# A change to a kernel

A Trainium2 kernel in Tile. Each change is traced through the code before it is run; then its result is given, and at the end why.

## The inputs

From the reference program:

~~~python
D_MODEL = 1024
BATCH = 1
SEQ = 2048
DEPTH = 2
N_MEM = 256
N_MIXERS = 2
N_A = (DEPTH + 1) // 2
N_B = DEPTH // 2
MIX_WIDTH = D_MODEL
MEM_HEADS = 4
MEM_HEAD_DIM = MIX_WIDTH // 4 // MEM_HEADS
MEM_WIDTH = MEM_HEADS * MEM_HEAD_DIM
MIXER_WIDTH = MIX_WIDTH - MEM_WIDTH
GLA_HEADS = 4
GLA_DV = MIXER_WIDTH // GLA_HEADS
GLA_DK = GLA_DV // 2
GLA_HK = GLA_HEADS * GLA_DK
GLA_GATE_RANK = 16
GLA_GATE_TAU = 16.0
GLA_CHUNK = 64
GLA_IN = 2 * GLA_HK + MIXER_WIDTH + GLA_GATE_RANK + MEM_WIDTH + MIX_WIDTH
DIL_GROUPS = ((128, 1), (512, 4), (2048, 16))
DIL_HEADS = 6
DIL_HEAD_DIM = MIXER_WIDTH // DIL_HEADS
DIL_IN = len(DIL_GROUPS) * 3 * MIXER_WIDTH + MEM_WIDTH + MIX_WIDTH
ROPE_THETA = 500000.0
ROPE_DIM = DIL_HEAD_DIM // 4
NORM_EPS = 1e-6
kernel_name = "hybrid_gla_dilated_memxattn"
_drawn_inputs = setup_inputs
def setup_inputs(seed: int = 0) -> dict:
    key = jax.random.key(seed)
    ks = jax.random.split(key, 16)
    f32 = jnp.float32
    nrm = lambda k, shape, scale: jax.random.normal(k, shape, f32) * scale
    return {
        "x": nrm(ks[0], (BATCH, SEQ, D_MODEL), 1.0),
        "mem": nrm(ks[1], (BATCH, N_MEM, D_MODEL), 1.0),
        "mem_norm_w": 1.0 + nrm(ks[2], (D_MODEL,), 0.02),
        "norm_w": 1.0 + nrm(ks[3], (DEPTH, D_MODEL), 0.02),
        "w_memkv": nrm(ks[4], (DEPTH, D_MODEL, 2 * MEM_WIDTH), D_MODEL ** -0.5),
        "w_out": nrm(ks[5], (DEPTH, MIX_WIDTH, D_MODEL), MIX_WIDTH ** -0.5),
        "w_in_a": nrm(ks[6], (N_A, D_MODEL, GLA_IN), D_MODEL ** -0.5),
        "w_gate_up": nrm(ks[7], (N_A, GLA_GATE_RANK, GLA_HK), GLA_GATE_RANK ** -0.5),
        "b_gate": nrm(ks[8], (N_A, GLA_HK), 0.1),
        "gla_norm_w": 1.0 + nrm(ks[9], (N_A, GLA_DV), 0.02),
        "w_in_b": nrm(ks[10], (N_B, D_MODEL, DIL_IN), D_MODEL ** -0.5),
        "final_norm_w": 1.0 + nrm(ks[11], (D_MODEL,), 0.02),
    }
def setup_inputs(seed=0):
    import zlib
    import numpy as np
    out = dict(_drawn_inputs(seed))
    spreads = {}
    factors = {'mem_norm_w': 8.0,
     'norm_w': 3.057,
     'b_gate': 2.872,
     'gla_norm_w': 5.984,
     'final_norm_w': 2.829}
    for name, (base, spread) in spreads.items():
        noise = np.random.default_rng([zlib.crc32(name.encode()), seed]).standard_normal(out[name].shape)
        drawn = base * np.exp(spread * noise) if base else spread * noise
        out[name] = __import__('jax').numpy.asarray(drawn.astype(out[name].dtype))
    for name, factor in factors.items():
        out[name] = (out[name] * factor).astype(out[name].dtype)
    return out
~~~

## The kernel

This version passes the check below. Parts that the changes do not touch are left out, as marked.

~~~python
import math
from contextlib import ExitStack
import concourse.bass as bass
import concourse.tile as tile
from concourse import mybir
F32 = mybir.dt.float32
F32R = mybir.dt.float32r
F16 = mybir.dt.float16
BF16 = mybir.dt.bfloat16
I32 = mybir.dt.int32
AF = mybir.ActivationFunctionType
ALU = mybir.AluOpType
AX = mybir.AxisListType
P = 128
T = 2048
D = 1024
KT = 8
NB = 16
EPS = 1e-6
HA = 4
DK = 96
DV = 192
NMEM = 256
SQ = 2.0 ** -16
SP = 2.0 ** 14
NEG = -3.0e38
GROUPS = ((1, 16), (4, 4), (16, 1))
SWAP = [(i + 16) % 32 for i in range(32)]
def trunk(ctx, tc, a, out):
    nc = tc.nc
    PE, V, A, G, SY = nc.tensor, nc.vector, nc.scalar, nc.gpsimd, nc.sync
    uid = [0]
    def tl(pool, shape, dt, tag):
        uid[0] += 1
        return pool.tile(shape, dt, name=f"{tag}_{uid[0]}", tag=tag)
    def pool(name, bufs=1, side="left", space=None):
        kw = {"space": space} if space is not None else {"side": side}
        return tc.tile_pool(name=name, bufs=bufs, **kw)
    PS = bass.MemoryType.PSUM
# ... lines 40 to 43 left out
    dram = ctx.enter_context(pool("dram", 1, space=bass.MemoryType.DRAM))
    cp = ctx.enter_context(pool("const", 1))
    sp = ctx.enter_context(pool("small", 4))
    stg = ctx.enter_context(pool("stg", 1))
    def bank(p_):
        return tl(p_, [P, 512], F32, p_.name)
    def cload(name, shape, dt=F32, src=None):
        t = tl(cp, shape, dt, name)
        SY.dma_start(t, a[name] if src is None else src)
        return t
# ... lines 54 to 60 left out
    G.memset(one1, 1.0)
    def bcast_row(ap, n):
        return bass.AP(tensor=ap.tensor, offset=ap.offset, ap=[[0, P], [1, n]])
    def pow2(dst_s, dst_inv, src, lo, target):
        e = tl(sp, [P, 1], F32, "p2e")
        V.tensor_scalar(out=e, in0=src, scalar1=lo, scalar2=None, op0=ALU.max)
        V.tensor_scalar(out=e.bitcast(I32), in0=e.bitcast(I32), scalar1=0x7F800000,
                        scalar2=None, op0=ALU.bitwise_and)
        V.tensor_scalar(out=dst_inv, in0=e, scalar1=1.0 / target, scalar2=None, op0=ALU.mult)
        V.reciprocal(dst_s, dst_inv)
    def colsum(src):
        t = bank(ps_tr)
        PE.matmul(t[:, 0:1], ones, src, start=True, stop=True)
        return t[:, 0:1]
    def load_w(wt, srcs, n, invh, staging, tag):
        raw = tl(staging, [P, KT, n], F32, tag) if n <= 256 else tl(staging, [P, KT * 400], F32, tag)[:, :KT * n].rearrange("p (k n) -> p k n", k=KT)
        for c0, ap in srcs:
            m = ap.shape[1]
            v = ap.rearrange("(k p) n -> p k n", p=P)
            for k0 in (0, 4):
                SY.dma_start(raw[:, k0:k0 + 4, c0:c0 + m], v[:, k0:k0 + 4, :])
        rm = tl(sp, [P, 1], F32, "rm")
        V.tensor_reduce(out=rm, in_=raw.rearrange("p k n -> p (k n)"), axis=AX.X,
                        op=ALU.max, apply_absolute_value=True)
        tot = colsum(rm)
        s = tl(sp, [P, 1], F32, "ws")
        inv = tl(cp, [P, 1], F32, f"winv{uid[0]}")
        pow2(s, inv, tot, 2.0 ** -20, 2.0 ** 13)
        A.activation(out=wt[:, 0], in_=raw, func=AF.Copy, scale=s)
        V.scalar_tensor_tensor(out=wt[:, 1], in0=raw, scalar=s, in1=wt[:, 0],
                               op0=ALU.mult, op1=ALU.subtract)
        if invh is not None:
            V.tensor_tensor(out=inv, in0=inv, in1=invh, op=ALU.mult)
        return inv
    def load_w256(ap, invh, wpool, spool=None):
        wt = tl(wpool, [P, 2, KT, 256], F16, "w")
        return wt, load_w(wt, [(0, ap)], 256, invh, spool or stg, "stg")
    def rstd_of(ss, n, dim):
        t = tl(sp, [P, n], F32, f"rs{n}")
        A.activation(out=t, in_=ss, func=AF.Ln, scale=1.0 / dim, bias=eps)
        A.activation(out=t, in_=t, func=AF.Exp, scale=-0.5)
        return t
    def rowss(x, junkp):
        j = tl(junkp, [P, D], BF16, "e")
        ss = tl(sp, [P, 1], F32, "ss")
        A.activation(out=j, in_=x, func=AF.Square, accum_out=ss)
        return ss
    def split_T(src, n, emit):
        for k0 in range(0, n, 4):
            k1 = min(k0 + 4, n)
            t = bank(ps_tr)
            for k in range(k0, k1):
                PE.transpose(t[:, (k - k0) * P:(k - k0 + 1) * P], src[:, k * P:(k + 1) * P], ident)
            emit(k0, k1, t[:, :(k1 - k0) * P])
    def mm3(o, sh, sl, mh, ml, first, last):
        PE.matmul(o, sh, mh, start=first, stop=False)
        PE.matmul(o, sh, ml, start=False, stop=False)
        PE.matmul(o, sl, mh, start=False, stop=last)
    def proj(o, hT, wt, c0, n):
        for k in range(KT):
            mm3(o, hT[:, 0, k, :], hT[:, 1, k, :], wt[:, 0, k, c0:c0 + n], wt[:, 1, k, c0:c0 + n],
                k == 0, k == KT - 1)
    def mem_kv(i, memT, kt_, vm, spools):
        wk = tl(spools[0], [P, KT, 256], F32, "stg")
        SY.dma_start(wk, a["w_memkv"][i, :, 0:256].rearrange("(k p) n -> p k n", p=P))
# ... lines 126 to 138 left out
        V.tensor_copy(vm.rearrange("p a b -> p (a b)"), t)
    def mem_attn(kt_, vm, qm, om, wk, tg):
        qmT = tl(wk, [P, 256], F32, tg[0])
        def emit(k0, k1, t):
            V.tensor_copy(qmT, t)
        split_T(qm, 2, emit)
        den = tl(sp, [P, 4], F32, "mden")
        mx = tl(sp, [P, 4], F32, "mmx")
        ps = []
        for hh in range(2):
            s = bank(ps_g)
            for pr in range(2):
                PE.matmul(s[:, pr * 256:(pr + 1) * 256], qmT[hh * 64:(hh + 1) * 64, pr * P:(pr + 1) * P],
                          kt_[hh * 64:(hh + 1) * 64, pr, :], start=True, stop=True)
            m2 = mx[:, hh * 2:hh * 2 + 2]
            V.tensor_reduce(out=m2, in_=s.rearrange("p (a b) -> p a b", a=2), axis=AX.X, op=ALU.max)
            V.tensor_scalar(out=m2, in0=m2, scalar1=-0.125, scalar2=None, op0=ALU.mult)
            p_ = tl(wk, [P, 512], F32, tg[1 + hh])
            ps.append(p_)
            for pr in range(2):
                j = pr * 2 + hh
                A.activation(out=p_[:, pr * 256:(pr + 1) * 256], in_=s[:, pr * 256:(pr + 1) * 256],
                             func=AF.Exp, scale=0.125, bias=m2[:, pr:pr + 1], accum_out=den[:, j:j + 1])
        o = bank(ps_g)
        for hh in range(2):
            def emit2(k0, k1, t, hh=hh):
                A.activation(out=ps[hh], in_=t, func=AF.Copy)
            split_T(ps[hh], 4, emit2)
            pt = ps[hh]
            for pr in range(2):
                j = pr * 2 + hh
                for m in range(2):
                    PE.matmul(o[:, j * 64:(j + 1) * 64], pt[:, (pr * 2 + m) * P:(pr * 2 + m + 1) * P],
                              vm[:, m, j * 64:(j + 1) * 64], start=m == 0, stop=m == 1)
        V.reciprocal(den, den)
        for j in range(4):
            V.tensor_scalar(out=om[:, j * 64:(j + 1) * 64], in0=o[:, j * 64:(j + 1) * 64],
                            scalar1=den[:, j:j + 1], scalar2=None, op0=ALU.mult)
    def silu(ps, n, inv, neg, dst, wk):
        e = tl(wk, [P, 512], F32, "e")
        for c0 in range(0, n, 512 if len(inv) == 1 else 256):
            j = c0 // 256
            w = min(n, 512) if len(inv) == 1 else 256
            V.tensor_scalar(out=e[:, c0:c0 + w], in0=ps[:, c0:c0 + w], scalar1=neg[j], scalar2=87.0,
                            op0=ALU.mult, op1=ALU.min)
        A.activation(out=e[:, :n], in_=e[:, :n], func=AF.Exp)
        A.activation(out=e[:, :n], in_=e[:, :n], func=AF.Ln, bias=one1)
        A.activation(out=e[:, :n], in_=e[:, :n], func=AF.Exp, scale=-1.0)
        for c0 in range(0, n, 512 if len(inv) == 1 else 256):
            j = c0 // 256
            w = min(n, 512) if len(inv) == 1 else 256
            V.scalar_tensor_tensor(out=dst[:, c0:c0 + w], in0=ps[:, c0:c0 + w], scalar=inv[j],
                                   in1=e[:, c0:c0 + w], op0=ALU.mult, op1=ALU.mult)
    def neg_of(inv):
        t = tl(cp, [P, 1], F32, f"neg{uid[0]}")
        V.tensor_scalar(out=t, in0=inv, scalar1=-1.0, scalar2=None, op0=ALU.mult)
        return t
    x, w_in_a, w_in_b = a["x"], a["w_in_a"], a["w_in_b"]
    hT_d = [tl(dram, [P, 2, KT, P], F16, f"hTd{b}") for b in range(NB)]
    og_d = [tl(dram, [P, 768], F32, f"ogd{b}") for b in range(NB)]
    x1_d = tl(dram, [T, D], F32, "x1d")
    o_d = [[tl(dram, [P, T], F32, f"od{h}_{g}") for g in range(3)] for h in range(6)]
    st_d = [tl(dram, [2, 3, T], F32, f"std{h}") for h in range(6)]
    f_d = [tl(dram, [3, T], F32, f"fd{h}") for h in range(6)]
    kv_d = tl(dram, [2, P, 512], F32, "kvd")
    br_d = [tl(dram, [P, T], F32, f"brd{k}") for k in range(KT)]
    pa_ctx = ctx.enter_context(ExitStack())
    ca = pa_ctx.enter_context(pool("ca", 1))
    wp = pa_ctx.enter_context(pool("wpa", 5))
    sga = pa_ctx.enter_context(pool("sga", 1))
    KT0 = tl(ca, [P, 2, NMEM], F32, "KT0")
    V0 = tl(ca, [P, 2, 256], F32, "V0")
    def norm_w_scaled(i, p_):
        nwb = tl(p_, [P, D], F32, f"nwb{i}")
        SY.dma_start(nwb, bcast_row(a["norm_w"][i], D))
        m = tl(sp, [P, 1], F32, "rm")
        V.tensor_reduce(out=m, in_=nwb, axis=AX.X, op=ALU.max, apply_absolute_value=True)
        s = tl(sp, [P, 1], F32, "ws")
        inv = tl(cp, [P, 1], F32, f"invh{i}")
        pow2(s, inv, m, 2.0 ** -20, 2.0 ** 9)
        V.tensor_scalar(out=nwb, in0=nwb, scalar1=s, scalar2=None, op0=ALU.mult)
        return nwb, inv
    with ExitStack() as c1:
        k0 = c1.enter_context(pool("k0", 1, "right"))
        w1 = c1.enter_context(pool("w1", 1, "right"))
        s1 = c1.enter_context(pool("s1", 1, "right"))
        k1 = c1.enter_context(pool("k1", 2, "right"))
        k2 = c1.enter_context(pool("k2", 1, "right"))
        def load_x(b):
            xt = tl(k1, [P, D], F32, "x")
            SY.dma_start(xt, x[b * P:(b + 1) * P, :])
            return xt
        xts = {0: load_x(0)}
        nw0, invh0 = norm_w_scaled(0, k0)
        def lw1(cols):
            n = sum(c[1] for c in cols)
            wt = tl(w1, [P, 2, KT, n], F16, f"w1_{cols[0][0]}")
            srcs, o = [], 0
            for c0, m in cols:
                srcs.append((o, w_in_a[:, c0:c0 + m]))
                o += m
            return wt, load_w(wt, srcs, n, invh0, s1, "s1")
        wv0, iv0 = lw1([(768, 384), (1536, 16)])
        wv1, iv1 = lw1([(1152, 384)])
        wk_, ik = lw1([(384, 384)])
        wq_, iq = lw1([(0, 384)])
        iqs = tl(cp, [P, 1], F32, "iqs")
        V.tensor_scalar(out=iqs, in0=iq, scalar1=DK ** -0.5, scalar2=None, op0=ALU.mult)
        wgu = tl(k0, [17, 384], F32, "wgu")
        SY.dma_start(wgu[0:16, :], a["w_gate_up"])
        SY.dma_start(wgu[16:17, :], a["b_gate"])
        gnw = tl(ca, [P, DV], F32, "gnw")
        SY.dma_start(gnw, bcast_row(a["gla_norm_w"][0], DV))
        tri = tl(k0, [P, P], F32, "tri")
# ... lines 253 to 260 left out
        for i in range(2):
            t = tl(k0, [P, 512], F32, f"AT{i}")
            G.memset(t, 0.0)
            ATs.append(t)
        S = tl(k1, [DK, HA, DV], F32, "S")
        G.memset(S, 0.0)
        def ga(b):
            xt = xts.pop(b)
            if b + 1 < NB:
                xts[b + 1] = load_x(b + 1)
            r = rstd_of(rowss(xt, k2), 1, D)
            V.scalar_tensor_tensor(out=xt, in0=xt, scalar=r, in1=nw0, op0=ALU.mult, op1=ALU.mult)
            hT = tl(k1, [P, 2, KT, P], F16, "hT")
            def emit(k0, k1_, t):
                hi = hT[:, 0, k0:k1_, :].rearrange("p k n -> p (k n)")
                A.activation(out=hi, in_=t, func=AF.Copy)
                V.tensor_tensor(out=hT[:, 1, k0:k1_, :].rearrange("p k n -> p (k n)"), in0=t, in1=hi,
                                op=ALU.subtract)
            split_T(xt, KT, emit)
            SY.dma_start(hT_d[b], hT)
            return hT
        def pre(b, hT):
            v = tl(k1, [P, 768], F32, "v")
            p0 = bank(ps_mm)
            proj(p0[:, :400], hT, wv0, 0, 400)
            gl = tl(k2, [P, 16], F32, "gl")
            V.tensor_scalar(out=gl, in0=p0[:, 384:400], scalar1=iv0, scalar2=None, op0=ALU.mult)
            A.activation(out=v[:, 0:384], in_=p0[:, :384], func=AF.Copy, scale=iv0)
            t = bank(ps_tr)
            PE.transpose(t[:16, :P], gl, ident)
            glT = tl(k2, [32, P], F32, "glT")
            G.memset(glT, 1.0)
            V.tensor_copy(glT[0:16, :], t[:16, :P])
            z = bank(ps_g)
            PE.matmul(z[:, :384], glT[0:17, :], wgu, start=True, stop=True)
            la = tl(k2, [P, 384], F32, "la")
            A.activation(out=la, in_=z[:, :384], func=AF.Abs)
            A.activation(out=la, in_=la, func=AF.Exp, scale=-1.0)
            A.activation(out=la, in_=la, func=AF.Ln, bias=one1)
            V.scalar_tensor_tensor(out=la, in0=z[:, :384], scalar=0.0, in1=la, op0=ALU.min,
                                   op1=ALU.subtract)
            bb = bank(ps_g)
            PE.matmul(bb[:, :384], tri, la, start=True, stop=True)
            eb = tl(k1, [P, 384], F32, "eb")
            enb = tl(k1, [P, 384], F32, "enb")
            elb = tl(k1, [P, 384], F32, "elb")
            A.activation(out=enb, in_=bb[:, :384], func=AF.Exp, scale=-1.0)
            A.activation(out=eb, in_=bb[:, :384], func=AF.Exp)
            br = bank(ps_g)
            PE.matmul(br[:, :384], rev, la, start=True, stop=True)
            A.activation(out=elb, in_=br[:, :384], func=AF.Exp)
            dc = bank(ps_g)
            for h in range(HA):
                PE.matmul(dc[:DK, 2 * h:2 * h + 2], la[:, h * DK:(h + 1) * DK], ind, start=True, stop=True)
            dec = tl(k1, [DK, 8], F32, "dec")
            A.activation(out=dec, in_=dc[:DK, 0:8], func=AF.Exp)
            p1 = bank(ps_mm)
            proj(p1[:, :384], hT, wv1, 0, 384)
            A.activation(out=v[:, 384:768], in_=p1[:, :384], func=AF.Copy, scale=iv1)
            p2 = bank(ps_mm)
            proj(p2[:, :384], hT, wk_, 0, 384)
            V.scalar_tensor_tensor(out=enb, in0=p2[:, :384], scalar=ik, in1=enb, op0=ALU.mult, op1=ALU.mult)
            V.scalar_tensor_tensor(out=elb, in0=p2[:, :384], scalar=ik, in1=elb, op0=ALU.mult, op1=ALU.mult)
            p3 = bank(ps_mm)
            proj(p3[:, :384], hT, wq_, 0, 384)
            V.scalar_tensor_tensor(out=eb, in0=p3[:, :384], scalar=iqs, in1=eb, op0=ALU.mult, op1=ALU.mult)
            return v, eb, enb, elb, dec
        def gla(b, r, S):
            v, eb, enb, elb, dec = r
            qT = tl(k1, [DK, 512], F32, "qT")
            kT = tl(k1, [DK, 512], F32, "kT")
            for src, dst, on_act in ((enb, kT, True), (eb, qT, False)):
                t = bank(ps_tr)
                for h in range(HA):
                    PE.transpose(t[:DK, h * P:(h + 1) * P], src[:, h * DK:(h + 1) * DK], ident)
                if on_act:
                    A.activation(out=dst, in_=t[:DK, :], func=AF.Copy)
                else:
                    V.tensor_copy(dst, t[:DK, :])
            am = bank(ps_g)
            for h in range(HA):
                PE.matmul(am[:, h * P:(h + 1) * P], kT[:, h * P:(h + 1) * P], qT[:, h * P:(h + 1) * P],
                          start=True, stop=True)
            AT = ATs[b % 2]
            V.copy_predicated(AT.rearrange("p (h i) -> p h i", h=HA),
                              cmask.unsqueeze(1).to_broadcast([P, HA, P]),
                              am.rearrange("p (h i) -> p h i", h=HA))
            Ss = [S]
            for c in range(2):
                Sn = tl(k1, [DK, HA, DV], F32, "S")
                for hp in range(2):
                    t = bank(ps_g)
                    for hh in range(2):
                        h = hp * 2 + hh
                        PE.matmul(t[:DK, hh * DV:(hh + 1) * DV], elb[c * 64:(c + 1) * 64, h * DK:(h + 1) * DK],
                                  v[c * 64:(c + 1) * 64, h * DV:(h + 1) * DV], start=True, stop=True)
                    for hh in range(2):
                        h = hp * 2 + hh
                        V.scalar_tensor_tensor(out=Sn[:, h, :], in0=Ss[-1][:, h, :],
                                               scalar=dec[:, 2 * h + c:2 * h + c + 1],
                                               in1=t[:DK, hh * DV:(hh + 1) * DV], op0=ALU.mult, op1=ALU.add)
                Ss.append(Sn)
                if c == 0:
                    ob = [bank(ps_o), bank(ps_o)]
                    for h in range(HA):
                        o = ob[h // 2][:, (h % 2) * DV:(h % 2 + 1) * DV]
                        PE.matmul(o, AT[:, h * P:(h + 1) * P], v[:, h * DV:(h + 1) * DV], start=True, stop=False)
                        for cc in range(2):
                            PE.matmul(o[cc * 64:(cc + 1) * 64, :],
                                      qT[:, h * P + cc * 64:h * P + (cc + 1) * 64], Ss[cc][:, h, :],
                                      start=False, stop=True)
            ss = tl(sp, [P, 4], F32, "ss4")
            oj = tl(k2, [P, DV], BF16, "oj")
            for h in range(HA):
                A.activation(out=oj, in_=ob[h // 2][:, (h % 2) * DV:(h % 2 + 1) * DV], func=AF.Square,
                             accum_out=ss[:, h:h + 1])
            r4 = rstd_of(ss, 4, DV)
            og = tl(k1, [P, 768], F32, "og")
            for h in range(HA):
                V.scalar_tensor_tensor(out=og[:, h * DV:(h + 1) * DV],
                                       in0=ob[h // 2][:, (h % 2) * DV:(h % 2 + 1) * DV],
                                       scalar=r4[:, h:h + 1], in1=gnw, op0=ALU.mult, op1=ALU.mult)
            SY.dma_start(og_d[b], og)
            return Ss[-1]
        pres = {0: pre(0, ga(0))}
        hT1 = ga(1)
        w2 = []
        wo = []
        for b in range(NB):
            S = gla(b, pres.pop(b), S)
            if b + 1 < NB:
                hTn = ga(b + 2) if b + 2 < NB else None
                pres[b + 1] = pre(b + 1, hT1)
                hT1 = hTn
            if b == 1:
                big = tl(s1, [P, KT * 400], F32, "s1")
                memT = big[:, 0:2048].rearrange("p (k n) -> p k n", k=KT)
                mnw = big[:, 2048:3072]
                SY.dma_start(mnw, bcast_row(a["mem_norm_w"], D))
                for m in range(2):
                    mt = tl(k1, [P, D], F32, "x")
                    SY.dma_start(mt, a["mem"][m * P:(m + 1) * P, :])
                    r = rstd_of(rowss(mt, k2), 1, D)
                    V.scalar_tensor_tensor(out=mt, in0=mt, scalar=r, in1=mnw, op0=ALU.mult, op1=ALU.mult)
                    def emit(k0_, k1_, t, m=m):
                        V.tensor_copy(memT[:, k0_:k1_, m * P:(m + 1) * P], t.rearrange("p (k n) -> p k n", n=P))
                    split_T(mt, KT, emit)
                mem_kv(0, memT, KT0, V0, (stg, sga))
                tk = tl(k2, [P, 2, 256], F32, "e")
                tv = tl(k2, [P, 2, 256], F32, "e2")
                mem_kv(1, memT, tk, tv, (stg, sga))
                SY.dma_start(kv_d[0], tk.rearrange("p a b -> p (a b)"))
                SY.dma_start(kv_d[1], tv.rearrange("p a b -> p (a b)"))
# ... lines 414 to 419 left out
    with ExitStack() as c2:
        wo_p = c2.enter_context(pool("wo", 1, "right"))
        k1 = c2.enter_context(pool("a2k1", 2, "right"))
        k2 = c2.enter_context(pool("a2k2", 1, "right"))
# ... lines 424 to 435 left out
        V.tensor_reduce(out=rm, in_=V0.rearrange("p a b -> p (a b)"), axis=AX.X, op=ALU.max,
                        apply_absolute_value=True)
        tot = colsum(rm)
        V.tensor_reduce(out=bmix, in_=gnw, axis=AX.X, op=ALU.max, apply_absolute_value=True)
        V.tensor_scalar(out=bmix, in0=bmix, scalar1=14.0, scalar2=None, op0=ALU.mult)
        V.tensor_tensor(out=bmix, in0=tot, in1=bmix, op=ALU.max)
        def a2_q(b):
# ... lines 443 to 450 left out
            return hT, om
        def a2_gate(hT):
            sg = tl(k1, [P, D], F32, "sg")
            for gh in range(2):
# ... lines 455 to 467 left out
            return sg, st, cj
        def a2_branch(b, om, sg, st):
            og = tl(k2, [P, 768], F32, "og")
            SY.dma_start(og, og_d[b])
# ... lines 472 to 476 left out
            def emit(k0, k1_, t):
                hi = bT[:, 0, k0:k1_, :].rearrange("p k n -> p (k n)")
                A.activation(out=hi, in_=t, func=AF.Copy)
                V.tensor_tensor(out=bT[:, 1, k0:k1_, :].rearrange("p k n -> p (k n)"), in0=t, in1=hi,
                                op=ALU.subtract)
# ... lines 482 to 503 left out
        hT, om = a2_q(0)
# ... lines 505 to 514 left out
    def vblk(t, g, j):
        nph, nb = GROUPS[g]
        return t.rearrange("p (l f) -> p f l", f=nph)[:, j // nb, (j % nb) * P:(j % nb + 1) * P]
    def perm(t, g):
        return t if g == 0 else t.rearrange("p (l f) -> p f l", f=GROUPS[g][0])
    def gdst(t, g, c):
        if g == 0:
            return t[:, c * 512:(c + 1) * 512]
        f = GROUPS[g][0]
        n = 512 // f
        return t.rearrange("p (f l) -> p f l", f=f)[:, :, c * n:(c + 1) * n]
    cb = ctx.enter_context(pool("cb", 1))
    masks = {}
    for nm, n in (("mw", 256), ("mf", P)):
        masks[nm] = tl(cb, [P, n], F32, nm)
        SY.dma_start(masks[nm], a[nm])
    KT1 = tl(cb, [P, 2, NMEM], F32, "KT1")
    SY.dma_start(KT1.rearrange("p a b -> p (a b)"), kv_d[0])
    V1 = tl(cb, [P, 2, 256], F32, "V1")
    SY.dma_start(V1.rearrange("p a b -> p (a b)"), kv_d[1])
    rope = tl(cb, [64, T], F32, "rope")
    SY.dma_start(rope, a["rope"])
    c3 = ctx.enter_context(ExitStack())
    gk = c3.enter_context(pool("gk", 1))
    bk = c3.enter_context(pool("bk", 2))
    wp = c3.enter_context(pool("wpb", 4))
    c4 = c3.enter_context(ExitStack())
    vp = c4.enter_context(pool("vp", 3))
    qp = c4.enter_context(pool("qp", 2))
    fsc = {}
    def wbase(u):
        return u[1] * 2304 + u[0] * 256
    def load_qk(u):
        base = wbase(u)
        wq, iq = load_w256(w_in_b[:, base:base + 256], invh1, wp)
        wk, ik = load_w256(w_in_b[:, base + 768:base + 1024], invh1, wp)
        sc = tl(cp, [P, 1], F32, f"sc{u}")
        V.tensor_scalar(out=sc, in0=iq, scalar1=ik, scalar2=(128.0 ** -0.5) / (SQ * SQ), op0=ALU.mult,
                        op1=ALU.mult)
        return wq, wk, sc, neg_of(sc)
# ... lines 555 to 558 left out
        V.tensor_scalar(out=f, in0=iv, scalar1=1.0 / (SQ * SP), scalar2=None, op0=ALU.mult)
# ... lines 560 to 580 left out
    def proj_qk(u, i, w_):
        g = u[1]
        qk = []
        for w, nm in ((w_[0], "q"), (w_[1], "k")):
            dst = tl(qp, [P, 2, T], F16, nm)
            qk.append(dst)
            for c in range(4):
                cs = slice(c * 512, (c + 1) * 512)
                t = bank(ps_mm)
                for k in range(KT):
                    mm3(t, w[:, 0, k, i * P:(i + 1) * P], w[:, 1, k, i * P:(i + 1) * P],
                        h2T[:, 0, k, cs], h2T[:, 1, k, cs], k == 0, k == KT - 1)
                sh = tl(bk, [64, 512], F32, "sh")
                V.stream_shuffle(sh[32:64, :], t[0:32, :], SWAP)
                G.tensor_tensor(out=sh[32:64, :], in0=sh[32:64, :], in1=rope[32:64, cs], op=ALU.mult)
                V.tensor_tensor(out=t[0:32, :], in0=t[0:32, :], in1=rope[0:32, cs], op=ALU.mult)
                V.tensor_tensor(out=t[0:32, :], in0=t[0:32, :], in1=sh[32:64, :], op=ALU.add)
                hi = gdst(dst[:, 0, :], g, c)
                A.activation(out=hi, in_=perm(t, g), func=AF.Copy, scale=SQ)
                V.scalar_tensor_tensor(out=gdst(dst[:, 1, :], g, c), in0=perm(t, g), scalar=SQ, in1=hi,
                                       op0=ALU.mult, op1=ALU.subtract)
        return qk
    def attend(u, i, qk, vts, w_):
        hp, g = u
        sc, nsc = w_[2], w_[3]
        nph, nb = GROUPS[g]
        h = hp * 2 + i
        q, k_ = qk
        st = tl(sp, [P, 32], F32, "st")
# ... lines 610 to 674 left out
    def gate_unit(hp, w_):
        wg, ig = w_
        ng = neg_of(ig)
        nm = tl(gk, [32, 3, P], F32, "nm")
        dn = tl(gk, [32, 3, P], F32, "dn")
        for i in range(2):
            for s_, t in ((0, nm), (1, dn)):
                SY.dma_start(t[i * 16:(i + 1) * 16], st_d[hp * 2 + i][s_].rearrange("g (q l) -> q g l", q=16))
        mn = tl(gk, [32, P], F32, "mn")
        V.tensor_tensor(out=mn, in0=nm[:, 0, :], in1=nm[:, 1, :], op=ALU.min)
        V.tensor_tensor(out=mn, in0=mn, in1=nm[:, 2, :], op=ALU.min)
        for g in range(3):
            V.tensor_tensor(out=nm[:, g, :], in0=mn, in1=nm[:, g, :], op=ALU.subtract)
        A.activation(out=nm, in_=nm, func=AF.Exp)
        V.tensor_tensor(out=dn, in0=dn, in1=nm, op=ALU.mult)
        V.tensor_tensor(out=mn, in0=dn[:, 0, :], in1=dn[:, 1, :], op=ALU.add)
        V.tensor_tensor(out=mn, in0=mn, in1=dn[:, 2, :], op=ALU.add)
        V.reciprocal(mn, mn)
        for g in range(3):
            V.scalar_tensor_tensor(out=nm[:, g, :], in0=nm[:, g, :], scalar=fsc[hp, g][0:32, :], in1=mn,
                                   op0=ALU.mult, op1=ALU.mult)
        for i in range(2):
            SY.dma_start(f_d[hp * 2 + i].rearrange("g (q l) -> q g l", q=16), nm[i * 16:(i + 1) * 16])
        for c in range(4):
            for i in range(2):
                h = hp * 2 + i
                cs = slice(c * 512, (c + 1) * 512)
                t = bank(ps_mm)
                for k in range(KT):
                    mm3(t, wg[:, 0, k, i * P:(i + 1) * P], wg[:, 1, k, i * P:(i + 1) * P],
                        h2T[:, 0, k, cs], h2T[:, 1, k, cs], k == 0, k == KT - 1)
                sg = tl(gk, [P, 512], F32, "sg")
                silu(t, 512, [ig], [ng], sg, gk)
                acc = tl(gk, [P, 16, 32], F32, "acc")
                for g in range(3):
                    fb = tl(gk, [P, 16, 32], F32, "fb")
                    src = f_d[h][g, c * 32:(c + 1) * 32]
                    SY.dma_start(fb, bass.AP(tensor=src.tensor, offset=src.offset, ap=[[0, P], [P, 16], [1, 32]]))
                    og = tl(gk, [P, 512], F32, "og")
                    if g == 0:
                        SY.dma_start(og, o_d[h][g][:, cs])
                        V.tensor_tensor(out=acc, in0=og.rearrange("p (l q) -> p q l", q=16), in1=fb, op=ALU.mult)
                    elif g == 1:
                        SY.dma_start(og.rearrange("p (f l) -> p f l", f=4), gdst(o_d[h][g], g, c))
                        ov_ = og.rearrange("p (f l r) -> p r f l", f=4, r=4)
                        fv = fb.rearrange("p (r f) l -> p r f l", f=4)
                        V.tensor_tensor(out=fv, in0=ov_, in1=fv, op=ALU.mult)
                        V.tensor_tensor(out=acc, in0=acc, in1=fb, op=ALU.add)
                    else:
                        SY.dma_start(og.rearrange("p (f l) -> p f l", f=16), gdst(o_d[h][g], g, c))
                        ov_ = og.rearrange("p (q l) -> p q l", q=16)
                        G.tensor_tensor(out=fb, in0=ov_, in1=fb, op=ALU.mult)
                        V.tensor_tensor(out=acc, in0=acc, in1=fb, op=ALU.add)
                sv = sg.rearrange("p (l q) -> p q l", q=16)
                V.tensor_tensor(out=sv, in0=acc, in1=sv, op=ALU.mult)
                SY.dma_start(br_d[h][:, cs], sg)
    def mem_unit():
        wg, ig = load_w256(w_in_b[:, 7936:8192], invh1, wp)
        ng = neg_of(ig)
        wm, im = load_w256(w_in_b[:, 6912:7168], invh1, wp)
        for c in range(4):
            cs = slice(c * 512, (c + 1) * 512)
            onats = [tl(bk, [P, 2, 256], F32, "pm") for _ in range(2)]
            for p_ in range(4):
                u = slice(c * 512 + p_ * P, c * 512 + (p_ + 1) * P)
                t = bank(ps_mm)
                for k in range(KT):
                    mm3(t[:, :256], h2T[:, 0, k, u], h2T[:, 1, k, u], wm[:, 0, k, :], wm[:, 1, k, :],
                        k == 0, k == KT - 1)
                qm = tl(gk, [P, 256], F32, "acc")
                A.activation(out=qm, in_=t[:, :256], func=AF.Copy, scale=im)
                mem_attn(KT1, V1, qm, onats[p_ // 2][:, p_ % 2, :], gk, ("nm", "fb", "og"))
            for pr in range(2):
                t = bank(ps_mm)
                for k in range(KT):
                    mm3(t, wg[:, 0, k, pr * P:(pr + 1) * P], wg[:, 1, k, pr * P:(pr + 1) * P],
                        h2T[:, 0, k, cs], h2T[:, 1, k, cs], k == 0, k == KT - 1)
                sg = tl(gk, [P, 512], F32, "sg")
                silu(t, 512, [ig], [ng], sg, gk)
                t2 = bank(ps_tr)
                for p_ in range(4):
                    PE.transpose(t2[:, p_ * P:(p_ + 1) * P], onats[p_ // 2][:, p_ % 2, pr * P:(pr + 1) * P], ident)
                V.tensor_tensor(out=sg, in0=t2, in1=sg, op=ALU.mult)
                SY.dma_start(br_d[6 + pr][:, cs], sg)
    units = [(hp, g) for hp in range(3) for g in range(3)]
    wv = load_v(units[0])
    wqk = load_qk(units[0])
    vts = proj_v(units[0], wv)
    qk = proj_qk(units[0], 0, wqk)
    for n, u in enumerate(units):
# ... lines 765 to 774 left out
        if not last:
            if u[1] == 0 and u[0] > 0:
                gate_unit(u[0] - 1, gate_w)
            qk = proj_qk(units[n + 1], 0, wqk)
            vts = proj_v(units[n + 1], wv)
    c4.close()
    wr = c3.enter_context(pool("wr", 1))
    wh, wl = [], []
    def load_wo(j, p_):
        raw = tl(stg, [P, KT, 256], F32, "stg")
        SY.dma_start(raw, a["w_out"][1, :, j * 256:(j + 1) * 256].rearrange("(k p) n -> p k n", p=P))
        hi = tl(wr, [P, KT, 256], F32R, f"wh{j}")
        lo = tl(p_, [P, KT, 256], F32R, f"wl{j}")
        A.activation(out=hi, in_=raw, func=AF.Copy)
        V.tensor_tensor(out=lo, in0=raw, in1=hi.bitcast(F32), op=ALU.subtract)
        wh.append(hi)
        wl.append(lo)
    mem_unit()
    for j in range(3):
        load_wo(j, wr)
    gate_unit(2, load_w256(w_in_b[:, 7680:7936], invh1, wp))
    ch.close()
    with ExitStack() as c5:
        f0 = c5.enter_context(pool("f0", 1, "right"))
        f1 = c5.enter_context(pool("f1", 2, "right"))
        load_wo(3, f0)
        fw = tl(f0, [P, D], F32, "fw")
        SY.dma_start(fw, bcast_row(a["final_norm_w"], D))
        x1v = x1_d.rearrange("(b p) d -> b p d", p=P)
        ov = out.rearrange("(b p) d -> b p d", p=P)
        for p_ in range(NB):
            u = slice(p_ * P, (p_ + 1) * P)
            br = tl(f1, [P, KT, P], F32, "br")
            for k in range(KT):
# ... lines 809 to 827 left out
def _constants():
# ... lines 829 to 832 left out
    i = np.arange(P)
    same = (i[:, None] // 64) == (i[None, :] // 64)
    c["tri"] = (same & (i[:, None] <= i[None, :])).astype(f) / f(16)
    c["rev"] = (same & (i[:, None] > i[None, :])).astype(f) / f(16)
    c["ind"] = ((i[:, None] // 64) == np.arange(2)[None, :]).astype(f) / f(16)
    c["cmask"] = (same & (i[:, None] <= i[None, :])).astype(np.int32)
    half = 16
    inv = f(500000.0) ** (-np.arange(half, dtype=f) / f(half))
    tok = np.arange(T)
    ang = tok.astype(f)[None, :] * inv[:, None]
    co, si = np.cos(ang), np.sin(ang)
    c["rope"] = np.concatenate([co, co, -si, si], axis=0).astype(f)
    def mask(qt, kt):
        d = qt[:, None] - kt[None, :]
        return np.where((d >= 0) & (d <= P), f(0), f(NEG)).astype(f)
    c["mf"] = mask(i, i)
    c["mw"] = mask(i + P, np.arange(256))
    return c
_INS = {
    "x": (T, D), "mem": (NMEM, D), "mem_norm_w": (D,), "norm_w": (2, D), "w_memkv": (2, D, 512),
    "w_out": (2, D, D), "w_in_a": (D, 2832), "w_gate_up": (16, 384), "b_gate": (1, 384),
    "gla_norm_w": (1, DV), "w_in_b": (D, 8192), "final_norm_w": (D,),
}
def kernel(**inputs):
# ... lines 857 to 863 left out
    for n, v in data.items():
        arrays[f"in_{n}"] = v
        aps[n] = nc.dram_tensor(f"in_{n}", v.shape, mybir.dt.from_np(v.dtype), kind="ExternalInput").ap()
    out = nc.dram_tensor("out_0", (T, D), F32, kind="ExternalOutput").ap()
# ... lines 868 to 872 left out
~~~

## The check

Each version is built for the chip and then run in the instruction-level simulator with its race detector on. The run must end, and the outputs must be finite and agree with the reference within bounds. A version can fail by a data race, a semaphore race, a deadlock, NaN or inf, wrong values, a read of memory that it has not written, or a refusal by the build. The simulator fills memory that was never written with NaN and refuses most reads of bytes that still belong to an earlier tile. Tile gives a tile its slot at its first write; tiles of one tag take their slots in the order in which the code first writes them, while other ready work may be reordered; a deadlock over slots is found when the kernel is built.

## Change 1, to the kernel above

~~~diff
--- before.py
+++ after.py
@@ -73,7 +73,7 @@
         PE.matmul(t[:, 0:1], ones, src, start=True, stop=True)
         return t[:, 0:1]
     def load_w(wt, srcs, n, invh, staging, tag):
-        raw = tl(staging, [P, KT, n], F32, tag) if n <= 256 else tl(staging, [P, KT * 400], F32, tag)[:, :KT * n].rearrange("p (k n) -> p k n", k=KT)
+        raw = tl(staging, [P, KT, n], F32, tag)
         for c0, ap in srcs:
             m = ap.shape[1]
             v = ap.rearrange("(k p) n -> p k n", p=P)
@@ -199,7 +199,7 @@
     x1_d = tl(dram, [T, D], F32, "x1d")
     o_d = [[tl(dram, [P, T], F32, f"od{h}_{g}") for g in range(3)] for h in range(6)]
     st_d = [tl(dram, [2, 3, T], F32, f"std{h}") for h in range(6)]
-    f_d = [tl(dram, [3, T], F32, f"fd{h}") for h in range(6)]
+    f_d = [tl(dram, [4, 3, 512], F32, f"fd{h}") for h in range(6)]
     kv_d = tl(dram, [2, P, 512], F32, "kvd")
     br_d = [tl(dram, [P, T], F32, f"brd{k}") for k in range(KT)]
     pa_ctx = ctx.enter_context(ExitStack())
@@ -230,20 +230,19 @@
             return xt
         xts = {0: load_x(0)}
         nw0, invh0 = norm_w_scaled(0, k0)
-        def lw1(cols):
-            n = sum(c[1] for c in cols)
-            wt = tl(w1, [P, 2, KT, n], F16, f"w1_{cols[0][0]}")
-            srcs, o = [], 0
-            for c0, m in cols:
-                srcs.append((o, w_in_a[:, c0:c0 + m]))
-                o += m
-            return wt, load_w(wt, srcs, n, invh0, s1, "s1")
-        wv0, iv0 = lw1([(768, 384), (1536, 16)])
-        wv1, iv1 = lw1([(1152, 384)])
-        wk_, ik = lw1([(384, 384)])
-        wq_, iq = lw1([(0, 384)])
-        iqs = tl(cp, [P, 1], F32, "iqs")
-        V.tensor_scalar(out=iqs, in0=iq, scalar1=DK ** -0.5, scalar2=None, op0=ALU.mult)
+        xts[1] = load_x(1)
+        def lw1(c0, n, spool):
+            wt = tl(w1, [P, 2, KT, n], F16, f"w1_{c0}")
+            return wt, load_w(wt, [(0, w_in_a[:, c0:c0 + n])], n, invh0, spool, "stg")
+        wv2, iv2 = lw1(1280, 272, s1)
+        wv0, iv0 = lw1(768, 256, stg)
+        wv1, iv1 = lw1(1024, 256, sga)
+        wk1, ik1 = lw1(512, 256, s1)
+        wqk, iqk = lw1(256, 256, stg)
+        wq0, iq0 = lw1(0, 256, sga)
+        iqs = tl(cp, [P, 2], F32, "iqs")
+        for j, i_ in ((0, iq0), (1, iqk)):
+            V.tensor_scalar(out=iqs[:, j:j + 1], in0=i_, scalar1=DK ** -0.5, scalar2=None, op0=ALU.mult)
         wgu = tl(k0, [17, 384], F32, "wgu")
         SY.dma_start(wgu[0:16, :], a["w_gate_up"])
         SY.dma_start(wgu[16:17, :], a["b_gate"])
@@ -266,8 +265,8 @@
         G.memset(S, 0.0)
         def ga(b):
             xt = xts.pop(b)
-            if b + 1 < NB:
-                xts[b + 1] = load_x(b + 1)
+            if b + 2 < NB:
+                xts[b + 2] = load_x(b + 2)
             r = rstd_of(rowss(xt, k2), 1, D)
             V.scalar_tensor_tensor(out=xt, in0=xt, scalar=r, in1=nw0, op0=ALU.mult, op1=ALU.mult)
             hT = tl(k1, [P, 2, KT, P], F16, "hT")
@@ -279,13 +278,13 @@
             split_T(xt, KT, emit)
             SY.dma_start(hT_d[b], hT)
             return hT
-        def pre(b, hT):
+        def pre_a(hT):
             v = tl(k1, [P, 768], F32, "v")
             p0 = bank(ps_mm)
-            proj(p0[:, :400], hT, wv0, 0, 400)
+            proj(p0[:, :272], hT, wv2, 0, 272)
             gl = tl(k2, [P, 16], F32, "gl")
-            V.tensor_scalar(out=gl, in0=p0[:, 384:400], scalar1=iv0, scalar2=None, op0=ALU.mult)
-            A.activation(out=v[:, 0:384], in_=p0[:, :384], func=AF.Copy, scale=iv0)
+            V.tensor_scalar(out=gl, in0=p0[:, 256:272], scalar1=iv2, scalar2=None, op0=ALU.mult)
+            A.activation(out=v[:, 512:768], in_=p0[:, :256], func=AF.Copy, scale=iv2)
             t = bank(ps_tr)
             PE.transpose(t[:16, :P], gl, ident)
             glT = tl(k2, [32, P], F32, "glT")
@@ -314,17 +313,31 @@
                 PE.matmul(dc[:DK, 2 * h:2 * h + 2], la[:, h * DK:(h + 1) * DK], ind, start=True, stop=True)
             dec = tl(k1, [DK, 8], F32, "dec")
             A.activation(out=dec, in_=dc[:DK, 0:8], func=AF.Exp)
+            return hT, (v, eb, enb, elb, dec)
+        def pre_b(hT, r):
+            v = r[0]
             p1 = bank(ps_mm)
-            proj(p1[:, :384], hT, wv1, 0, 384)
-            A.activation(out=v[:, 384:768], in_=p1[:, :384], func=AF.Copy, scale=iv1)
+            proj(p1[:, 0:256], hT, wv0, 0, 256)
+            A.activation(out=v[:, 0:256], in_=p1[:, 0:256], func=AF.Copy, scale=iv0)
+            proj(p1[:, 256:512], hT, wv1, 0, 256)
+            A.activation(out=v[:, 256:512], in_=p1[:, 256:512], func=AF.Copy, scale=iv1)
+        def scaled(dst, ps, inv):
+            V.scalar_tensor_tensor(out=dst, in0=ps, scalar=inv, in1=dst, op0=ALU.mult, op1=ALU.mult)
+        def pre_c(hT, r):
+            v, eb, enb, elb, dec = r
             p2 = bank(ps_mm)
-            proj(p2[:, :384], hT, wk_, 0, 384)
-            V.scalar_tensor_tensor(out=enb, in0=p2[:, :384], scalar=ik, in1=enb, op0=ALU.mult, op1=ALU.mult)
-            V.scalar_tensor_tensor(out=elb, in0=p2[:, :384], scalar=ik, in1=elb, op0=ALU.mult, op1=ALU.mult)
+            proj(p2[:, 0:256], hT, wk1, 0, 256)
+            scaled(enb[:, 128:384], p2[:, 0:256], ik1)
+            scaled(elb[:, 128:384], p2[:, 0:256], ik1)
+        def pre_d(hT, r):
+            v, eb, enb, elb, dec = r
             p3 = bank(ps_mm)
-            proj(p3[:, :384], hT, wq_, 0, 384)
-            V.scalar_tensor_tensor(out=eb, in0=p3[:, :384], scalar=iqs, in1=eb, op0=ALU.mult, op1=ALU.mult)
-            return v, eb, enb, elb, dec
+            proj(p3[:, 256:512], hT, wqk, 0, 256)
+            scaled(enb[:, 0:128], p3[:, 384:512], iqk)
+            scaled(elb[:, 0:128], p3[:, 384:512], iqk)
+            scaled(eb[:, 256:384], p3[:, 256:384], iqs[:, 1:2])
+            proj(p3[:, 0:256], hT, wq0, 0, 256)
+            scaled(eb[:, 0:256], p3[:, 0:256], iqs[:, 0:1])
         def gla(b, r, S):
             v, eb, enb, elb, dec = r
             qT = tl(k1, [DK, 512], F32, "qT")
@@ -382,20 +395,25 @@
                                        scalar=r4[:, h:h + 1], in1=gnw, op0=ALU.mult, op1=ALU.mult)
             SY.dma_start(og_d[b], og)
             return Ss[-1]
-        pres = {0: pre(0, ga(0))}
-        hT1 = ga(1)
+        pres = {}
+        hs = [ga(0), ga(1)]
+        for b in range(2):
+            pres[b] = pre_a(hs[b])
+        for f in (pre_b, pre_c, pre_d):
+            for b in range(2):
+                f(*pres[b])
         w2 = []
         wo = []
         for b in range(NB):
-            S = gla(b, pres.pop(b), S)
-            if b + 1 < NB:
-                hTn = ga(b + 2) if b + 2 < NB else None
-                pres[b + 1] = pre(b + 1, hT1)
-                hT1 = hTn
+            hT = ga(b + 2) if b + 2 < NB else None
+            S = gla(b, pres.pop(b)[1], S)
+            if hT is not None:
+                pres[b + 2] = pre_a(hT)
+                for f in (pre_b, pre_c, pre_d):
+                    f(*pres[b + 2])
             if b == 1:
-                big = tl(s1, [P, KT * 400], F32, "s1")
-                memT = big[:, 0:2048].rearrange("p (k n) -> p k n", k=KT)
-                mnw = big[:, 2048:3072]
+                memT = tl(s1, [P, KT, NMEM], F32, "stg")
+                mnw = tl(k2, [P, D], F32, "mnw")
                 SY.dma_start(mnw, bcast_row(a["mem_norm_w"], D))
                 for m in range(2):
                     mt = tl(k1, [P, D], F32, "x")
@@ -528,18 +546,14 @@
     for nm, n in (("mw", 256), ("mf", P)):
         masks[nm] = tl(cb, [P, n], F32, nm)
         SY.dma_start(masks[nm], a[nm])
-    KT1 = tl(cb, [P, 2, NMEM], F32, "KT1")
-    SY.dma_start(KT1.rearrange("p a b -> p (a b)"), kv_d[0])
-    V1 = tl(cb, [P, 2, 256], F32, "V1")
-    SY.dma_start(V1.rearrange("p a b -> p (a b)"), kv_d[1])
-    rope = tl(cb, [64, T], F32, "rope")
+    rope = tl(cb, [P, T // 2], F32, "rope")
     SY.dma_start(rope, a["rope"])
     c3 = ctx.enter_context(ExitStack())
     gk = c3.enter_context(pool("gk", 1))
     bk = c3.enter_context(pool("bk", 2))
     wp = c3.enter_context(pool("wpb", 4))
     c4 = c3.enter_context(ExitStack())
-    vp = c4.enter_context(pool("vp", 3))
+    vp = c4.enter_context(pool("vp", 2))
     qp = c4.enter_context(pool("qp", 2))
     fsc = {}
     def wbase(u):
@@ -590,11 +604,15 @@
                 for k in range(KT):
                     mm3(t, w[:, 0, k, i * P:(i + 1) * P], w[:, 1, k, i * P:(i + 1) * P],
                         h2T[:, 0, k, cs], h2T[:, 1, k, cs], k == 0, k == KT - 1)
-                sh = tl(bk, [64, 512], F32, "sh")
-                V.stream_shuffle(sh[32:64, :], t[0:32, :], SWAP)
-                G.tensor_tensor(out=sh[32:64, :], in0=sh[32:64, :], in1=rope[32:64, cs], op=ALU.mult)
-                V.tensor_tensor(out=t[0:32, :], in0=t[0:32, :], in1=rope[0:32, cs], op=ALU.mult)
-                V.tensor_tensor(out=t[0:32, :], in0=t[0:32, :], in1=sh[32:64, :], op=ALU.add)
+                sh = tl(bk, [P, 512], F32, "sh")
+                r0 = 64 * (c // 2)
+                rc = rope[r0:r0 + 32, (c % 2) * 512:(c % 2 + 1) * 512]
+                rs = rope[r0 + 32:r0 + 64, (c % 2) * 512:(c % 2 + 1) * 512]
+                sw = sh[r0 + 32:r0 + 64, :]
+                V.stream_shuffle(sw, t[0:32, :], SWAP)
+                G.tensor_tensor(out=sw, in0=sw, in1=rs, op=ALU.mult)
+                V.tensor_tensor(out=t[0:32, :], in0=t[0:32, :], in1=rc, op=ALU.mult)
+                V.tensor_tensor(out=t[0:32, :], in0=t[0:32, :], in1=sw, op=ALU.add)
                 hi = gdst(dst[:, 0, :], g, c)
                 A.activation(out=hi, in_=perm(t, g), func=AF.Copy, scale=SQ)
                 V.scalar_tensor_tensor(out=gdst(dst[:, 1, :], g, c), in0=perm(t, g), scalar=SQ, in1=hi,
@@ -694,7 +712,9 @@
             V.scalar_tensor_tensor(out=nm[:, g, :], in0=nm[:, g, :], scalar=fsc[hp, g][0:32, :], in1=mn,
                                    op0=ALU.mult, op1=ALU.mult)
         for i in range(2):
-            SY.dma_start(f_d[hp * 2 + i].rearrange("g (q l) -> q g l", q=16), nm[i * 16:(i + 1) * 16])
+            fv = f_d[hp * 2 + i].rearrange("c g (q l) -> g q c l", q=16)
+            for g in range(3):
+                SY.dma_start(fv[g], nm[i * 16:(i + 1) * 16, g, :].rearrange("q (c l) -> q c l", c=4))
         for c in range(4):
             for i in range(2):
                 h = hp * 2 + i
@@ -703,32 +723,34 @@
                 for k in range(KT):
                     mm3(t, wg[:, 0, k, i * P:(i + 1) * P], wg[:, 1, k, i * P:(i + 1) * P],
                         h2T[:, 0, k, cs], h2T[:, 1, k, cs], k == 0, k == KT - 1)
-                sg = tl(gk, [P, 512], F32, "sg")
+                sg = tl(bk, [P, 512], F32, "sg")
                 silu(t, 512, [ig], [ng], sg, gk)
-                acc = tl(gk, [P, 16, 32], F32, "acc")
-                for g in range(3):
-                    fb = tl(gk, [P, 16, 32], F32, "fb")
-                    src = f_d[h][g, c * 32:(c + 1) * 32]
-                    SY.dma_start(fb, bass.AP(tensor=src.tensor, offset=src.offset, ap=[[0, P], [P, 16], [1, 32]]))
-                    og = tl(gk, [P, 512], F32, "og")
-                    if g == 0:
-                        SY.dma_start(og, o_d[h][g][:, cs])
-                        V.tensor_tensor(out=acc, in0=og.rearrange("p (l q) -> p q l", q=16), in1=fb, op=ALU.mult)
-                    elif g == 1:
-                        SY.dma_start(og.rearrange("p (f l) -> p f l", f=4), gdst(o_d[h][g], g, c))
-                        ov_ = og.rearrange("p (f l r) -> p r f l", f=4, r=4)
-                        fv = fb.rearrange("p (r f) l -> p r f l", f=4)
-                        V.tensor_tensor(out=fv, in0=ov_, in1=fv, op=ALU.mult)
-                        V.tensor_tensor(out=acc, in0=acc, in1=fb, op=ALU.add)
-                    else:
-                        SY.dma_start(og.rearrange("p (f l) -> p f l", f=16), gdst(o_d[h][g], g, c))
-                        ov_ = og.rearrange("p (q l) -> p q l", q=16)
-                        G.tensor_tensor(out=fb, in0=ov_, in1=fb, op=ALU.mult)
-                        V.tensor_tensor(out=acc, in0=acc, in1=fb, op=ALU.add)
+                fb = tl(gk, [P, 3, 16, 32], F32, "fb")
+                src = f_d[h][c, 0, :]
+                SY.dma_start(fb.rearrange("p g q l -> p (g q l)"),
+                             bass.AP(tensor=src.tensor, offset=src.offset, ap=[[0, P], [1, 1536]]))
+                og = tl(bk, [P, 3, 512], F32, "og")
+                SY.dma_start(og[:, 0, :], o_d[h][0][:, cs])
+                SY.dma_start(og[:, 1, :].rearrange("p (f l) -> p f l", f=4), gdst(o_d[h][1], 1, c))
+                SY.dma_start(og[:, 2, :].rearrange("p (f l) -> p f l", f=16), gdst(o_d[h][2], 2, c))
+                G.tensor_tensor(out=fb[:, 2], in0=og[:, 2, :].rearrange("p (q l) -> p q l", q=16),
+                                in1=fb[:, 2], op=ALU.mult)
+                V.tensor_tensor(out=fb[:, 0], in0=og[:, 0, :].rearrange("p (l q) -> p q l", q=16),
+                                in1=fb[:, 0], op=ALU.mult)
+                f1v = fb[:, 1].rearrange("p (r f) l -> p r f l", f=4)
+                V.tensor_tensor(out=f1v, in0=og[:, 1, :].rearrange("p (f l r) -> p r f l", f=4, r=4),
+                                in1=f1v, op=ALU.mult)
+                acc = fb[:, 0]
+                V.tensor_tensor(out=acc, in0=acc, in1=fb[:, 1], op=ALU.add)
+                V.tensor_tensor(out=acc, in0=acc, in1=fb[:, 2], op=ALU.add)
                 sv = sg.rearrange("p (l q) -> p q l", q=16)
                 V.tensor_tensor(out=sv, in0=acc, in1=sv, op=ALU.mult)
                 SY.dma_start(br_d[h][:, cs], sg)
-    def mem_unit():
+    def mem_unit(mc, mk):
+        KT1 = tl(mc, [P, 2, NMEM], F32, "KT1")
+        SY.dma_start(KT1.rearrange("p a b -> p (a b)"), kv_d[0])
+        V1 = tl(mc, [P, 2, 256], F32, "V1")
+        SY.dma_start(V1.rearrange("p a b -> p (a b)"), kv_d[1])
         wg, ig = load_w256(w_in_b[:, 7936:8192], invh1, wp)
         ng = neg_of(ig)
         wm, im = load_w256(w_in_b[:, 6912:7168], invh1, wp)
@@ -741,15 +763,15 @@
                 for k in range(KT):
                     mm3(t[:, :256], h2T[:, 0, k, u], h2T[:, 1, k, u], wm[:, 0, k, :], wm[:, 1, k, :],
                         k == 0, k == KT - 1)
-                qm = tl(gk, [P, 256], F32, "acc")
+                qm = tl(mk, [P, 256], F32, "qm")
                 A.activation(out=qm, in_=t[:, :256], func=AF.Copy, scale=im)
-                mem_attn(KT1, V1, qm, onats[p_ // 2][:, p_ % 2, :], gk, ("nm", "fb", "og"))
+                mem_attn(KT1, V1, qm, onats[p_ // 2][:, p_ % 2, :], mk, ("qmT", "mp", "mpt"))
             for pr in range(2):
                 t = bank(ps_mm)
                 for k in range(KT):
                     mm3(t, wg[:, 0, k, pr * P:(pr + 1) * P], wg[:, 1, k, pr * P:(pr + 1) * P],
                         h2T[:, 0, k, cs], h2T[:, 1, k, cs], k == 0, k == KT - 1)
-                sg = tl(gk, [P, 512], F32, "sg")
+                sg = tl(bk, [P, 512], F32, "sg")
                 silu(t, 512, [ig], [ng], sg, gk)
                 t2 = bank(ps_tr)
                 for p_ in range(4):
@@ -783,20 +805,23 @@
     def load_wo(j, p_):
         raw = tl(stg, [P, KT, 256], F32, "stg")
         SY.dma_start(raw, a["w_out"][1, :, j * 256:(j + 1) * 256].rearrange("(k p) n -> p k n", p=P))
-        hi = tl(wr, [P, KT, 256], F32R, f"wh{j}")
+        hi = tl(p_, [P, KT, 256], F32R, f"wh{j}")
         lo = tl(p_, [P, KT, 256], F32R, f"wl{j}")
         A.activation(out=hi, in_=raw, func=AF.Copy)
         V.tensor_tensor(out=lo, in0=raw, in1=hi.bitcast(F32), op=ALU.subtract)
         wh.append(hi)
         wl.append(lo)
-    mem_unit()
-    for j in range(3):
+    cm = c3.enter_context(ExitStack())
+    mem_unit(cm.enter_context(pool("mc", 1)), cm.enter_context(pool("mk", 2)))
+    for j in range(2):
         load_wo(j, wr)
     gate_unit(2, load_w256(w_in_b[:, 7680:7936], invh1, wp))
+    cm.close()
     ch.close()
     with ExitStack() as c5:
         f0 = c5.enter_context(pool("f0", 1, "right"))
         f1 = c5.enter_context(pool("f1", 2, "right"))
+        load_wo(2, f0)
         load_wo(3, f0)
         fw = tl(f0, [P, D], F32, "fw")
         SY.dma_start(fw, bcast_row(a["final_norm_w"], D))
@@ -841,7 +866,8 @@
     tok = np.arange(T)
     ang = tok.astype(f)[None, :] * inv[:, None]
     co, si = np.cos(ang), np.sin(ang)
-    c["rope"] = np.concatenate([co, co, -si, si], axis=0).astype(f)
+    tab = np.concatenate([co, co, -si, si], axis=0)
+    c["rope"] = np.concatenate([tab[:, :T // 2], tab[:, T // 2:]], axis=0).astype(f)
     def mask(qt, kt):
         d = qt[:, None] - kt[None, :]
         return np.where((d >= 0) & (d <= P), f(0), f(NEG)).astype(f)
~~~

### Trace

1. Hunks in the diff's order.
 - `load_w`: staging is always `[P, KT, n]`.
 - `f_d`: `[3, T]` becomes `[4, 3, 512]`.
 - `lw1`: six weight tiles replace four, with staging in `s1`, `stg` and `sga` under tag "stg". `xts[1] = load_x(1)` is added and `iqs` becomes `[P, 2]`.
 - `ga`: it prefetches `x[b+2]` instead of `x[b+1]` (pool `k1`, tag "x", 2 slots).
 - `pre` splits into `pre_a` to `pre_d`, with banks from `ps_mm`.
 - Main loop: `ga(b + 2)` comes before `gla(b)`. At `b == 1`, `memT` moves to `s1` "stg" and `mnw` to `k2`.
 - Phase B: `KT1`/`V1` move, `rope` is folded to 128 rows, and `vp` drops to 2 slots.
 - `proj_qk`: `sh` has 128 rows with offset `r0`.
 - `gate_unit`: `fb` and `og` cover three groups.
 - `mem_unit`: new pools `mc` and `mk`.
 - `load_wo`: `wh` goes to `p_`, and two blocks go to `f0`.
 - `_constants`: the rope layout.

2. Do the new weight columns cover the old ones? Old layout: q 0..383, k 384..767, v 768..1535, gate 1536..1551. `lw1(1280, 272)` gives v columns 512..767 and the 16 gate columns at 256..271, matching `v[:, 512:768]` and `p0[:, 256:272]`. `wv0` and `wv1` give v 0..511. `wk1` at 512 gives k 128..383. `wqk` at 256 gives q 256..383 in `p3[:, 256:384]` and k 0..127 in `p3[:, 384:512]`. `wq0` gives q 0..255. The map is complete.

3. Does the second group in bank `p1` or `p3` damage the first? By the Trainium skill's page on PSUM, a first matmul clears written-bits over the bank, not data. Group one has finished all KT steps before group two's first matmul, and nothing accumulates onto it later, so its values stay. The read of the first half and the PE writes to the second half share one tile, and Tile serializes two engines on one bank.

4. Space in the first phase: `s1` falls from 8·400·4 = 12800 bytes to 8·272·4 = 8704, a drop of 4096. `mnw` adds 1024·4 = 4096 to `k2`. The `w1` widths sum to 1552 both before and after. The balance is level apart from a few `[P, 1]` constants.

5. Tag "x" in `k1`, two slots, first writes in code order. Before the `ga` calls: x0, x1. `ga(0)` pops x0 and requests x2, which needs x0's slot. Can x0 be released without x2? Its readers are `rowss`, the in-place scale and the transposes, none of which needs x2, and the x0 readers draw no later "x" tile. The request can be held while those run. `ga(1)` requests x3 the same way, after x1.

6. Iteration b=0: `ga(2)` pops x2, requests x4, and processes x2. x4 takes x2's slot once x2's transposes are done. Iteration b=1: `ga(3)` pops x3, requests x5, and processes x3. x5 takes x3's slot. On leaving `ga(3)`, both slots are promised to x4 and x5, and neither has a reader in the code so far.

7. Still b=1, the memory block runs: `mt = tl(k1, [P, D], F32, "x")`, then `SY.dma_start(mt, ...)`. This is the next first write of tag "x", after x5 and before x6. Which release can supply its slot? Only that of x4 or x5. The readers of x4 are in `ga(4)`, called at the start of iteration b=2; those of x5 are in `ga(5)`, at b=3.

8. Could the scheduler run `ga(4)`'s work on x4 ahead of the `mt` load? Its first reader is `rowss(xt, k2)`, which writes `j = tl(junkp, [P, D], BF16, "e")`, tag "e" of `k2`, one slot. In code order the "e" first writes around here are: x3's `j` in `ga(3)`, mt0's `j`, mt1's `j`, `tk`, then x4's `j`. So x4's `j` cannot be first written before mt0's `j`. mt0's `j` is the output of the Square over `mt`, which needs the `mt` load.

9. The chain closes. The mt0 load needs x4's (or x5's) slot; x4's release needs x4's `rowss`; that needs the "e" slot after mt0's, mt1's and `tk`'s use; mt0's use needs the mt0 load. The x5 route is longer: `ga(5)` is behind `ga(4)` in the same "e" order. The in-order `ps_tr` banks repeat the dependence, since mt0's `split_T` banks precede x4's.

10. Did the earlier prefetch have this cycle? At b=1 `ga(3)` requested only x4, so the slot of x3 became free when x3's transposes ended. mt0 took it, mt1 took it after mt0, and x5 was requested only in `ga(4)`. One slot remained usable by `mt`; the deeper prefetch removes exactly that one.

11. The rest, briefly. Rope: for c=2, `r0` = 64, `rc` is rows 64..95 and `rs` rows 96..127, which hold the cos and sin rows of the second half of `tab`, columns 0..511, as tokens 1024..1535 need. GpSimd's operands all sit on partitions 96..127 of SBUF. The VectorE ops pair PSUM `t` with one SBUF input, so no two SBUF inputs are in different quadrants.

12. `f_d`: `fv[g]` is (q, c, l) over `[c, g, q·32+l]`. The reader takes 1536 contiguous floats at chunk c, which land as (g, q, l) in `fb`. All three groups are written before the read through the same tile. The permuted operands keep the old per-group views.

13. `mem_unit`: `KT1` and `V1` are loaded from `kv_d` before the first `mem_attn`. Tags "qmT", "mp" and "mpt" have two slots in `mk`, and both `ps` tiles use different tags. `wh` order stays 0, 1, 2, 3. Phase-B space cannot be formed: `proj_v`'s and `attend`'s tiles are among the left-out lines.

14. Weighing: the arithmetic remaps hold. The fault is the cycle of step 9, a slot cycle that does not depend on timing, because slot order within tags "x" and "e" is fixed by the code. It should be met while the kernel is built, before any simulated instruction. The one competing earlier risk is a space refusal in the unseen part of phase B, judged less likely. The forecast is a deadlock over slots.

Verdict before the run: it deadlocks (chance of passing: 4 in 100).

### Result

The version deadlocked.

~~~text
DeadlockException: Deadlock detected!
Tile stg_288_1416 (needed by I-1417, InstDMACopy from kernel.py::125) is waiting for a slot of tag 'stg' of pool 'stg' (bufs=1); all of that tag's slots are held by stg_282_1374.
Tile stg_289_1418 (needed by I-1419, InstDMACopy from kernel.py::127) is waiting for a slot of tag 'stg' of pool 'sga' (bufs=1); all of that tag's slots are held by stg_283_1376.
Tile x_270_1332 (needed by I-1333, InstDMACopy from kernel.py::420) is waiting for a slot of tag 'x' of pool 'k1' (bufs=2); all of that tag's slots are held by x_186_759, x_227_1044.
Tile glT_368_1888 (needed by I-1889, InstMemset from kernel.py::291) is waiting for a slot of tag 'glT' of pool 'k2' (bufs=1); all of that tag's slots are held by glT_320_1585.
If the tiles on a line above must be live at the same time, raise bufs= for their tag or give some of them another tag.
  line 894, in kernel: with tile.TileContext(nc) as tc, ExitStack() as ctx:
~~~

## Trying a fix

Steps 7 to 9 found it: x_270_1332 is `mt`, and the holders x_186_759 and x_227_1044 are x4 and x5. The stg and glT lines are downstream. `mt` needs slots outside tag "x"; tag "hT" is equally wide, and its current tiles' readers all come earlier.

~~~diff
--- before.py
+++ after.py
@@ -417,5 +417,5 @@
                 SY.dma_start(mnw, bcast_row(a["mem_norm_w"], D))
                 for m in range(2):
-                    mt = tl(k1, [P, D], F32, "x")
+                    mt = tl(k1, [P, D], F32, "hT")
                     SY.dma_start(mt, a["mem"][m * P:(m + 1) * P, :])
                     r = rstd_of(rowss(mt, k2), 1, D)
~~~

The order of tag "hT" becomes hT2, hT3, mt0, mt1, hT4. mt0 waits for `pre_d` of block 2 and mt1 for that of block 3, both earlier in the code, so the cycle opens while the two-block prefetch stays. Both shapes take 4096 bytes per partition, so no space is added. The remaining risk is phase B, where `vp` has two slots and the lines of `proj_v` and `attend` are left out. Chance of passing: 84 in 100.

The patched version passed the check.

The run confirms that taking `mt` off tag "x" cures the fault with the prefetch two blocks deep and phase B accepted; it was not run on a chip. That the stg lines are downstream rests partly on left-out lines of `mem_kv`. "`mt` needs slots outside tag "x"" is too strong: drawing x5 after the memory block would also serve. Given up: hT4 and hT5 now wait for mt0's and mt1's last readers.

## Why change 1 failed

The rule is stated under "The check": Tile gives a slot at first write, and tiles of one tag are first written in code order. So a one-off tile takes its turn behind each prefetch requested before it. Before the change, `ga(3)` requested only x4, which left x3's slot to `mt`. With x5 drawn as well, `mt` needs the slot of x4 or x5, whose readers stand behind `mt`'s `rowss` in tag "e" of `k2`. The message prints no "e" line; that link follows from the code and the rule.

On a chip. The build stops while the instructions are being ordered, so no program exists and nothing reaches a chip.

The trace in hindsight. Steps 6 to 9 hold and decided the case. The message confirms the waiting tile and its two holders, while the "e" link remains the trace's own deduction from the code. Step 10 correctly names what protected the earlier kernel. Step 13 left the space of the second phase open because of left-out lines in `proj_v` and `attend`; the patched version passed with that phase unchanged, which settles it. The trace did not foresee the `stg`, `sga` and `glT` lines, which likely follow from the same cycle. It named no second fault.

To carry over. When a prefetch is made deeper in a tag, list every other first write in that tag, one-off blocks included. Where the prefetched tiles can hold all of its slots, check whether their readers must wait for such a block, through data or through the slot order of another tag.
